# A change to a kernel

A Trainium2 kernel in raw Bass. Each change is traced through the code before it is run; then its result is given, and at the end why.

## The inputs

From the reference program:

~~~python
D_MODEL = 1024
BATCH = 1
SEQ = 512
DEPTH = 2
DEC_BATCH = 8
DEC_SEQ = 4
PAST_LEN = 256
PAGE_SIZE = 128
N_MIXERS = 2
CONV_EXPAND = 2
D_CONV = CONV_EXPAND * D_MODEL
CONV_WIDTH = 31
CONV_STATE = CONV_WIDTH - 1
N_HEADS = 16
HEAD_DIM = D_MODEL // N_HEADS
N_KV_GROUPS = 4
HEADS_PER_GROUP = N_HEADS // N_KV_GROUPS
D_ATTN = N_HEADS * HEAD_DIM
D_KV = N_KV_GROUPS * HEAD_DIM
CMP_BLOCK = 32
CMP_STRIDE = 16
CMP_HIDDEN = 2 * HEAD_DIM
SEL_BLOCK = 64
N_SELECT = 16
WINDOW = 512
N_BRANCH = 3
N_KV_SLOTS = 6
N_PAGED_SLOTS = 4
Q_BLOCK = 64
NSA_IN = 2 * D_ATTN + N_KV_SLOTS * D_KV + N_BRANCH * N_HEADS
N_CONV_LAYERS = (DEPTH + 1) // 2
N_NSA_LAYERS = DEPTH // 2
NORM_EPS = 1e-6
FORCE_SCORE = 1e4
kernel_name = "conformer_conv_nsa_hybrid_step"
_drawn_inputs = setup_inputs
def setup_inputs(seed: int = 0) -> dict:
    key = jax.random.key(seed)
    ks = jax.random.split(key, 24)
    nrm = lambda k, shape, sc: jax.random.normal(k, shape, jnp.float32) * sc
    n_pages = PAST_LEN // PAGE_SIZE
    n_used = DEC_BATCH * n_pages
    n_pool = (5 * n_used + 3) // 4
    perm = jax.random.permutation(ks[0], n_pool)
    page_table = perm[:n_used].reshape(DEC_BATCH, n_pages).astype(jnp.int32)
    win_keep = min(WINDOW, PAST_LEN)
    return {
        "x_prompt": nrm(ks[1], (BATCH, SEQ, D_MODEL), 1.0),
        "x_sample": nrm(ks[2], (DEC_BATCH, DEC_SEQ, D_MODEL), 1.0),
        "cache_kv": nrm(ks[3], (N_NSA_LAYERS, n_pool, PAGE_SIZE, N_PAGED_SLOTS, N_KV_GROUPS, HEAD_DIM), 1.0),
        "state_kv_win": nrm(ks[4], (N_NSA_LAYERS, DEC_BATCH, win_keep, 2, N_KV_GROUPS, HEAD_DIM), 1.0),
        "state_conv": nrm(ks[5], (N_CONV_LAYERS, DEC_BATCH, CONV_STATE, D_CONV), 0.5),
        "page_table": page_table,
        "norm_g": 1.0 + nrm(ks[6], (DEPTH, D_MODEL), 0.02),
        "final_norm_g": 1.0 + nrm(ks[7], (D_MODEL,), 0.02),
        "conv_w_in": nrm(ks[8], (N_CONV_LAYERS, D_MODEL, 3 * D_CONV), D_MODEL ** -0.5),
        "conv_dw_w": nrm(ks[9], (N_CONV_LAYERS, CONV_WIDTH, D_CONV), CONV_WIDTH ** -0.5),
        "conv_dw_b": nrm(ks[10], (N_CONV_LAYERS, D_CONV), 0.02),
        "conv_ln_g": 1.0 + nrm(ks[11], (N_CONV_LAYERS, D_CONV), 0.02),
        "conv_ln_b": nrm(ks[12], (N_CONV_LAYERS, D_CONV), 0.02),
        "conv_w_out": nrm(ks[13], (N_CONV_LAYERS, D_CONV, D_MODEL), D_CONV ** -0.5),
        "nsa_w_in": nrm(ks[14], (N_NSA_LAYERS, D_MODEL, NSA_IN), D_MODEL ** -0.5),
        "nsa_w_out": nrm(ks[15], (N_NSA_LAYERS, D_ATTN, D_MODEL), D_ATTN ** -0.5),
        "nsa_cmp_pe": nrm(ks[16], (N_NSA_LAYERS, 2, CMP_BLOCK, HEAD_DIM), 0.1),
        "nsa_cmp_w1": nrm(ks[17], (N_NSA_LAYERS, 2, CMP_BLOCK, HEAD_DIM, CMP_HIDDEN), (CMP_BLOCK * HEAD_DIM) ** -0.5),
        "nsa_cmp_w2": nrm(ks[18], (N_NSA_LAYERS, 2, CMP_HIDDEN, HEAD_DIM), CMP_HIDDEN ** -0.5),
    }
def setup_inputs(seed=0):
    import zlib
    import numpy as np
    out = dict(_drawn_inputs(seed))
    spreads = {}
    factors = {'final_norm_g': 2.865,
     'conv_dw_b': 3.995,
     'conv_ln_g': 7.023,
     'conv_ln_b': 8.0,
     'nsa_cmp_pe': 3.658}
    for name, (base, spread) in spreads.items():
        noise = np.random.default_rng([zlib.crc32(name.encode()), seed]).standard_normal(out[name].shape)
        drawn = base * np.exp(spread * noise) if base else spread * noise
        out[name] = jnp.asarray(drawn.astype(out[name].dtype))
    for name, factor in factors.items():
        out[name] = (out[name] * factor).astype(out[name].dtype)
    return out
~~~

## The kernel

This version passes the check below. Parts that the changes do not touch are left out, as marked.

~~~python
import numpy as np
import concourse.bass as bass
from concourse import mybir
from contextlib import ExitStack
F32 = mybir.dt.float32
F32R = mybir.dt.float32r
I32 = mybir.dt.int32
ACT = mybir.ActivationFunctionType
ALU = mybir.AluOpType
AX = mybir.AxisListType
P = 128
D = 1024
KT = D // P
NP_, NS_ = 512, 32
T = NP_ + NS_
TA = 256
TB = T - TA
Q = T // 4
SEQS, STEPS = 8, 4
DC = 2048
CT = DC // P
TAPS = 31
STATE = TAPS - 1
PTAPS = 12
PTAPS_LAST = 24
NSH = 4
NCG = 4
GW = NP_ + PTAPS_LAST - NSH
CSTEPS = TAPS - PTAPS + 1
EPS = 1e-6
HEADS, HD, GROUPS = 16, 64, 4
HPG = HEADS // GROUPS
PAST, PAGE = 256, 128
# ... lines 34 to 42 left out
VTOK = 2 * GROUPS * HD + GL
# ... lines 44 to 47 left out
BASE = 16512
def conv_steps_to(c):
    return CSTEPS * (c + 1) - (PTAPS_LAST - PTAPS if isinstance(c, int) and c == CT - 1 else 0)
def reaches(i, n):
    return not isinstance(i, int) or i >= n
SAMPLE_WIN = 8
def sample_unit(v):
    w, br = divmod(v, 2) if v < SAMPLE_WIN else (v - SAMPLE_WIN, 2)
    return w // 2, w % 2, br
def build(nc, io):
    ctx = ExitStack()
    with ctx:
        def at(name, shape, offset, dt=F32):
            return nc.alloc_sbuf_tensor_at(name, shape, dt, offset=offset)
        def sem(name):
            return ctx.enter_context(nc.semaphore(name))
        ROW = T * 4
        o = BASE
        X = at("X", [P, KT, T], o); o += KT * ROW
        SM = o; o += 12288
        HR = o; o += KT * ROW
# ... lines 69 to 71 left out
        NR = 229344 - 4 * ROW
        s = SM
        ones = at("ones", [P, P], s); s += P * 4
        ident = at("ident", [P, P], s); s += P * 4
        gains = at("gains", [P, 3, KT], s); s += 96
# ... lines 77 to 84 left out
        rstd4 = at("rstd4", [P, Q], NR + ROW)
        sq = at("sq", [P, 2, T], NR + 2 * ROW)
        Hh = at("Hh", [P, KT, T], HR, F32R)
        Xl = at("Xl", [P, KT, T], BASE, F32R)
        ringAh = at("ringAh", [P, 3, KT, P], W1R, F32R)
        diag = at("diag", [P, 2, PTAPS // NSH, NCG, 32], W1R + 3 * KT * P * 4)
        diag_last = at("diag_last", [P, PTAPS_LAST // NSH, NCG, 32], W1R)
        C = at("C", [P, CT, T], G0)
        s = G1
        Z1 = at("Z1", [P, CT, T], s); s += CT * ROW
        ringA = at("ringA", [P, 2, 3, KT, P], s); RINGA = s
        ringAl = at("ringAl", [P, 2, 3, KT, P], s, F32R)
        s += 2 * 3 * KT * P * 4
        VS = at("VS", [P, CT, SEQS, STATE + STEPS], s); s += CT * SEQS * (STATE + STEPS) * 4
        VP = at("VP", [P, 2, STATE + NP_], s); s += 2 * 2176
        sig = at("sig", [P, 2, T], s); s += 2 * ROW
        acc = at("acc", [P, NP_], s); s += NP_ * 4
        prod = at("prod", [P, 32, NS_], s); s += 32 * NS_ * 4
        wrep = at("wrep", [P, NCG, CT, 32], s); s += NCG * CT * 32 * 4
        istack = at("istack", [P, 32], s); s += 128
        G = at("G", [P, NCG, GW], s); s += NCG * GW * 4
# ... lines 106 to 111 stand in the diff
        s = VSR = RINGA + 2 * 3 * KT * P * 4
        ringE = at("ringE", [P, 3, KT, P], s); s += 3 * KT * P * 4
        BIAS = s
        bias = at("bias", [P, 2, NP_], s); s += 2 * NP_ * 4
        rowsel = at("rowsel", [NS_, 2, P], s)
        vcs = at("vcs", [P, GROUPS * HD], s); s += GROUPS * HD * 4
# ... lines 118 to 127 left out
        S = at("S", [P, 4, NP_], s); s += 4 * NP_ * 4
# ... lines 129 to 131 left out
        s = RINGA - 2048
        KTm = at("KTm", [P, 2, 2, T], s); s += 4 * ROW
        V = at("V", [P, 5, VTOK], s); s += 5 * VTOK * 4
        PTR = s
        PT = at("PT", [P, 2, NP_], s); s += 2 * NP_ * 4
# ... lines 137 to 184 left out
        one = at("one", [P, 1], s)
# ... lines 186 to 188 left out
        OS = at("OS", [P, 4, P], NR - 2048)
        gtmp = at("gtmp", [P, 2, 2, GL], NR - 2048)
        ps = ctx.enter_context(nc.psum_tensor("ps", [P, 8, 512], F32))
        def halves(i):
            return ((ps[:, 2 * i, 0:TA], slice(0, TA)), (ps[:, 2 * i + 1, 0:TB], slice(TA, T)))
# ... lines 194 to 197 left out
        def windows(ap, n):
            return bass.AP(ap.tensor, ap.offset, [list(ap.ap[0]), [1, NSH], [1, n]])
# ... lines 200 to 208 left out
        g_in = sem("g_in")
# ... lines 210 to 212 left out
        wC_in = [sem(f"wC_in{i}") for i in range(3)]
        store_p = sem("store_p")
        store_s = sem("store_s")
        stored = sem("stored")
        squared = sem("squared")
        sq_summed = sem("sq_summed")
        mean_sq = sem("mean_sq")
        inv_var = sem("inv_var")
        rstd_kept = sem("rstd_kept")
        rstd_ready = sem("rstd_ready")
        one_set = sem("one_set")
        h_ready = sem("h_ready")
        h1h_ready = sem("h1h_ready")
        h1l_ready = sem("h1l_ready")
        x_again = sem("x_again")
        wAh_ready = sem("wAh_ready")
        wAl_ready = sem("wAl_ready")
        diag_ready = sem("diag_ready")
        taps_done = sem("taps_done")
        ones_set = sem("ones_set")
        pads_set = sem("pads_set")
        gate_done = sem("gate_done")
        lin_done = sem("lin_done")
        z_done = sem("z_done")
# ... lines 237 to 240 left out
        v_ready = sem("v_ready")
# ... lines 242 to 251 left out
        wCh_ready = sem("wCh_ready")
        wCl_first = sem("wCl_first")
        wCl_ready = sem("wCl_ready")
# ... lines 255 to 323 left out
        ss_exp = sem("ss_exp")
        ss_step = sem("ss_step")
        ss_t = sem("ss_t")
# ... lines 327 to 332 stand in the diff
        x2_added = sem("x2_added")
        out2s_done = sem("out2s_done")
        x2s_added = sem("x2s_added")
# ... lines 336 to 346 left out
        def _(sp):
            for i in range(4):
                sp.dma_start(X[:, 2 * i:2 * i + 2], io["x"][:, 2 * i:2 * i + 2]).then_inc(x_in[i], 16)
            sp.dma_start(gains[:], io["gains"]).then_inc(gains_in, 16)
            def load_wA(c, par, turn):
                if turn is not None:
                    sp.wait_ge(z_done, c - 1)
# ... lines 354 to 357 left out
            for j in range(NCG):
                src = io["taps"][32 * j:32 * j + 32]
                n = CT * 32 - NSH + 1
                sp.dma_start(wrep[:, j].rearrange("p t k -> p (t k)")[:, 0:n], windows(src, n)).then_inc(wrep_in, 16)
            src = io["ident"][0:32, 0:32]
            sp.dma_start(istack[:], bass.AP(src.tensor, src.offset, [list(src.ap[0]), [0, NSH], [1, 32]])).then_inc(wrep_in, 16)
            load_wA(1, 1, None)
            sp.dma_start(VS[:], io["state"]).then_inc(state_in, 16)
# ... lines 366 to 377 stand in the diff
            load_wA(2, 0, 1)
            spread_taps(1, 1)
            load_wA(3, 1, 1)
            with sp.Fori(1, CT // 2 - 1) as j:
                spread_taps(2 * j, 0)
                load_wA(2 * j + 2, 0, j)
# ... lines 384 to 390 stand in the diff
                else:
                    sp.wait_ge(out1_done, n - 2)
                sp.dma_start(ringC[:, n % 3], io["w_c"][n]).then_inc(wC_in[n % 3], 16)
                if n == 2:
                    sp.dma_start(X[:], io["x"]).then_inc(x_again, 16)
                    sp.wait_ge(tail_kept, CT)
                    sp.dma_start(io["conv_p"], ctail[:]).then_inc(store_p, 16)
                    sp.wait_ge(v_ready, 2 * CT)
# ... lines 399 to 414 left out
            for n in range(3, FT):
# ... lines 416 to 422 left out
                if n == FT_KV + 3:
# ... lines 424 to 428 left out
                    sp.dma_start(io["v_new"][:, 0:4], V[:, 0:4, 0:2 * GROUPS * HD]).then_inc(stored, 16)
                    sp.dma_start(io["v_new"][0:NS_, 4], V[0:NS_, 4, 0:2 * GROUPS * HD]).then_inc(stored, 16)
# ... lines 431 to 454 left out
            for k in range(KT):
                sp.wait_ge(y_ready, k + 1)
                sp.dma_start(io["y"][:, k], X[:, k]).then_inc(stored, 16)
# ... lines 458 to 460 left out
        def _(pe):
            def add_up(bank, row, first, last, n=Q):
                for j in range(4):
                    mm = nc.tensor.matmul(ps[32 * j:32 * j + 32, bank, 0:n], ones[:, 0:32], row[:, n * j:n * j + n],
                                          start=first, stop=last)
                return mm
            def spread(bank, row4, n=Q):
                for j in range(4):
                    mm = nc.tensor.matmul(ps[:, bank + j, 0:n], ones[32 * j:32 * j + 1, :], row4[32 * j:32 * j + 1, 0:n],
                                          start=True, stop=True)
                return mm
            pe.wait_ge(ones_set, 1)
            for k in range(KT):
# ... lines 474 to 480 stand in the diff
                        mm = nc.tensor.matmul(dst, w, x[:, cols], start=begins, stop=ends)
                return mm
# ... lines 483 to 491 stand in the diff
            def add_to_mean(c):
                pe.wait_ge(conv_step, conv_steps_to(c))
                pe.wait_ge(pool_step, 7 * c + 7)
                add_up(0, C[:, c, :], c == 0, c == CT - 1).then_inc(c_summed, 1)
            def add_taps(c, diags):
                pe.wait_ge(diag_ready, c + 1)
                pe.wait_ge(g_in, 16 * NCG * (c + 1))
                if reaches(c, 1):
                    pe.wait_ge(conv_step, CSTEPS * c)
                for q, d in enumerate(diags):
                    for j in range(NCG):
                        mm = nc.tensor.matmul(ps[32 * j:32 * j + 32, 6], d[:, j, :], G[:, j, NSH * q:NSH * q + NP_],
                                              start=(q == 0), stop=(q == len(diags) - 1))
                mm.then_inc(taps_done, 1)
            def tile(c, par):
                if reaches(c, 1):
                    pe.wait_ge(sig_ready, c)
                project(c, par, 0, 0, gate_done)
                if reaches(c, 1):
                    add_taps(c - 1, [diag[:, 1 - par, q] for q in range(PTAPS // NSH)])
                    pe.wait_ge(v_ready, 2 * c)
                project(c, par, 1, 1, lin_done)
# ... lines 514 to 521 stand in the diff
                add_to_mean(c)
            add_taps(CT - 1, [diag_last[:, q] for q in range(PTAPS_LAST // NSH)])
            for c in range(9, CT):
                add_to_mean(c)
            pe.wait_ge(z_kept, CT)
            pe.wait_ge(mean_ready, 1)
            spread(4, mean4).then_inc(mean_ready, 1)
            pe.wait_ge(sig_ready, CT)
# ... lines 530 to 536 stand in the diff
                return split_product(halves(1 + (n + 1) % 3), ringCh[n % 3][:, k, :], ringCl[:, n % 3, k, :],
                                     Ch[:, k, :], Cl[:, k, :], k == 0, k == CT - 1)
            def sum_x(k):
                pe.wait_ge(squared, KT + CT + k + 1)
                add_up(0, sq[:, k % 2], k == 0, k == KT - 1).then_inc(sq_summed, 1)
            pe.wait_ge(wCh_ready, 2)
            pe.wait_ge(wCl_first, 2)
            for k in range(CT):
                pe.wait_ge(ch_ready, k + 1)
                pe.wait_ge(cl_ready, k + 1)
                for n in range(2):
                    mm = out1(n, k)
                    if k == CT - 1:
# ... lines 550 to 557 stand in the diff
                mm.then_inc(out1_done, 1)
                sum_x(n - 2)
            sum_x(KT - 2)
            sum_x(KT - 1)
            pe.wait_ge(rstd_kept, 3)
            spread(4, rstd4).then_inc(rstd_ready, 1)
            def f_part(n, k, pair, low):
                return split_product(halves(pair), ringEh[n % 2][:, k, :], ringEl[:, n % 3, k, :],
                                     Hh[:, k, :], low[:, k, :], k == 0, k == KT - 1)
# ... lines 567 to 648 left out
            for g in range(GROUPS):
                rows = slice(HD * (g % 2), HD * (g % 2) + HD)
# ... lines 651 to 671 left out
            for t in range(4):
                if t >= 1:
                    pe.wait_ge(cs_step, 9 * t - 8)
                for h in range(HEADS):
                    g, j = divmod(h, HPG)
                    rows = slice(HD * (g % 2), HD * (g % 2) + HD)
# ... lines 678 to 701 left out
            def transpose(i, u):
                t = u % 4
                pe.wait_ge(p_ready, 16 * i + u + 1)
                if u >= 2 or reaches(i, 1):
                    pe.wait_ge(pt_kept, 16 * i + u - 1)
                for k in range(t + 1):
                    mm = nc.tensor.transpose(ps[:, 4 + u % 2, P * k:P * k + P], weights_at(u)[:, P * k:P * k + P], ident[:])
                mm.then_inc(t_done, 1)
# ... lines 710 to 756 left out
            def sample_scores(v):
                gp, sg, br = sample_unit(v)
# ... lines 759 to 764 left out
                for q in range(4):
                    s_ = 4 * sg + q
                    rows = slice(32 * q, 32 * q + 32)
# ... lines 768 to 772 left out
                    nc.tensor.matmul(ps[rows, v % 2, 0:PAST], qblk[:, s_, gp, :], keys, start=True, stop=True)
                    mm = nc.tensor.matmul(ps[rows, v % 2, PAST:NKEY], qblk[:, s_, gp, :], KTm[:, br - 1, gp, NP_:T],
                                          start=True, stop=True)
                mm.then_inc(ss_done, 1)
            def sample_transpose(v):
                br = sample_unit(v)[2]
# ... lines 779 to 781 left out
                for k in range(1 if br == 0 else 2):
                    mm = nc.tensor.transpose(ps[:, 2 + v % 2, P * k:P * k + P], S[:, v % 4, P * k:P * k + P], ident[:])
                if br:
                    mm = nc.tensor.transpose(ps[0:NS_, 2 + v % 2, PAST:PAST + P], S[:, v % 4, PAST:NKEY], ident[:])
                mm.then_inc(ss_t, 1)
            def sample_pv(v):
                gp, sg, br = sample_unit(v)
                m = v // 2 if v < SAMPLE_WIN else v - 4
                pe.wait_ge(ss_pt, v + 1)
                if m >= 2:
                    pe.wait_ge(os_kept, m - 1)
# ... lines 793 to 817 stand in the diff
                        mm = nc.tensor.matmul(dst, w_o(n)[:, k, :], ZT[:, k, cols], start=(k == 0), stop=(k == KT - 1))
                return mm
            for v in range(16):
                n, quarter = divmod(v, 4)
                if v < 12:
                    sample_scores(v)
                if 2 <= v < 14:
# ... lines 825 to 830 stand in the diff
                    pe.wait_ge(wO_in[n], 16)
                    if n >= 2:
                        pe.wait_ge(x2_added, n - 1)
                mm = out2(n, range(2 * quarter, 2 * quarter + 2), [(ps[:, 6 + n % 2], slice(0, NP_))])
                if quarter == 3:
                    mm.then_inc(out2_done, 1)
            def sum_out(i):
                pe.wait_ge(squared, 2 * KT + CT + i + 1)
                add_up(7, sq2[:, i % 6], i == 0, i == KT - 1).then_inc(sq_summed, 1)
            pe.wait_ge(ss_ready, 12)
            for n in range(4, KT):
                pe.wait_ge(wO_in[n], 16)
                if n == 4:
                    out2(n, range(KT), halves(0)[:1])
                    pe.wait_ge(og_sample, 4)
                    mm = out2(n, range(KT), halves(0)[1:])
                else:
                    if n == 5:
                        pe.wait_ge(ss_pt, 12)
                    elif n == 6:
                        pe.wait_ge(os_kept, 8)
# ... lines 852 to 864 left out
            spread(2, rstd4).then_inc(rstd_ready, 1)
        @block.scalar
        def _(act):
            for k in range(KT):
                act.wait_ge(x_in[k // 2], 16)
                if k >= 2:
                    act.wait_ge(sq_summed, k - 1)
                nc.scalar.activation(sq[:, k % 2, :], X[:, k, :], ACT.Square).then_inc(squared, 1)
            act.wait_ge(one_set, 1)
            def root(n, cols=Q):
                nc.scalar.activation(scrap[:, 0:1], one[:], ACT.Sqrt)
                act.wait_ge(inv_var, n)
                nc.scalar.activation(rstd4[:, 0:cols], rstd4[:, 0:cols], ACT.Sqrt).then_inc(rstd_kept, 1)
            root(1)
            def high_wA(par, j):
                nc.scalar.activation(ringAh[:, j], ringA[:, par, j], ACT.Copy).then_inc(wAh_ready, 1)
# ... lines 881 to 883 left out
            for k in range(KT):
                act.wait_ge(h_ready, k + 1)
                nc.scalar.activation(Hh[:, k, :], X[:, k, :], ACT.Copy).then_inc(h1h_ready, 1)
            act.wait_ge(consts_in, 48)
            def tile(c, par, next_turn):
                act.wait_ge(gate_done, c + 1)
                if reaches(c, 2):
                    act.wait_ge(v_ready, 2 * c - 2)
                nc.scalar.activation(sig[:, par, 0:NP_].rearrange("p (b t) -> p b t", b=2), prompt_of(0), ACT.Sigmoid)
                nc.scalar.activation(sig[:, par, NP_:T], sample_of(0), ACT.Sigmoid).then_inc(sig_ready, 1)
                if next_turn is not None:
                    act.wait_ge(wA_in[1 - par], 16 * next_turn)
# ... lines 896 to 901 stand in the diff
                    act.wait_ge(conv_step, CSTEPS * c)
                nc.scalar.activation(tap_sum(1), VP[:, par, 1:1 + NP_], ACT.Copy, scale=tapc[:, par, 1:2]).then_inc(acc_set, 1)
                nc.scalar.activation(ctail[:, c, :], VP[:, par, NP_:NP_ + STATE], ACT.Copy).then_inc(tail_kept, 1)
                act.wait_ge(z_done, c + 1)
                nc.scalar.activation(Z1[:, c, 0:NP_].rearrange("p (b t) -> p b t", b=2), prompt_of(2), ACT.Silu)
                nc.scalar.activation(Z1[:, c, NP_:T], sample_of(2), ACT.Silu).then_inc(z_kept, 1)
                if next_turn is not None:
# ... lines 909 to 916 left out
            for n in range(2):
                act.wait_ge(wC_in[n], 16)
                if n == 1:
                    act.wait_ge(taps_done, CT)
                nc.scalar.activation(ringCh[n][:], ringC[:, n], ACT.Copy).then_inc(wCh_ready, 1)
# ... lines 922 to 933 stand in the diff
                nc.scalar.activation(ringCh[n % 3][:], ringC[:, n % 3], ACT.Copy).then_inc(wCh_ready, 1)
            for c in range(CT + 2):
                if c < CT:
                    act.wait_ge(scaled, c + 1)
                    nc.scalar.activation(C[:, c, :], C[:, c, :], ACT.Silu, scale=lng[:, c:c + 1],
                                         bias=lnb[:, c:c + 1]).then_inc(activated, 1)
                if c >= 2:
                    act.wait_ge(c_gated, c - 1)
                    nc.scalar.activation(Ch[:, c - 2, :], C[:, c - 2, :], ACT.Copy).then_inc(ch_ready, 1)
            def square_x(k):
                act.wait_ge(x_added, k + 1)
                act.wait_ge(sq_summed, KT + CT + k - 1)
                nc.scalar.activation(sq[:, k % 2, :], X[:, k, :], ACT.Square).then_inc(squared, 1)
            def high_wE(n):
                if n >= FT:
                    return
                act.wait_ge(wE_in[n % 3], 16 * (n // 3 + 1))
# ... lines 951 to 957 stand in the diff
            act.wait_ge(out1_done, 6)
            for n in range(2):
                high_wE(n)
# ... lines 961 to 964 left out
            for k in range(KT):
                act.wait_ge(h2_ready, k + 1)
                nc.scalar.activation(Hh[:, k, :], H2[:, k, :], ACT.Copy).then_inc(hh_ready, 1)
# ... lines 968 to 973 left out
            for i in range(5):
                rows = slice(0, P) if i < 4 else slice(P - NS_, P)
                act.wait_ge(tok_done, i + 1)
                nc.scalar.activation(V[0:rows.stop - rows.start, i, :].rearrange("p (b n) -> p b n", b=2),
                                     ps[rows, tok_bank(i):tok_bank(i) + 2, 0:VH], ACT.Copy).then_inc(v_kept, 1)
# ... lines 979 to 1051 left out
            def square_out(i, n):
                if i >= 6:
                    act.wait_ge(sq_summed, 2 * KT + CT + i - 5)
                nc.scalar.activation(sq2[:, i % 6], X[:, n, :], ACT.Square).then_inc(squared, 1)
# ... lines 1056 to 1071 left out
        def _(dve):
            nc.vector.memset(ones[:], 1.0).then_inc(ones_set, 1)
            nc.vector.memset(VP[:, :, 0:STATE], 0.0).then_inc(pads_set, 1)
            nc.vector.memset(one[:], 1.0).then_inc(one_set, 1)
            def inverse_variance(n, bank, count, done, cols=Q):
                dve.wait_ge(sq_summed, done)
                nc.vector.tensor_scalar(rstd4[:, 0:cols], ps[:, bank, 0:cols], 1.0 / count, EPS,
                                        ALU.mult, ALU.add).then_inc(mean_sq, 1)
                dve.wait_ge(mean_sq, n)
                nc.vector.reciprocal(rstd4[:, 0:cols], rstd4[:, 0:cols]).then_inc(inv_var, 1)
            def normalized(dst, src, gain, factor):
                return nc.vector.scalar_tensor_tensor(quarters(dst), quarters(src), gain, factor, ALU.mult, ALU.mult)
            def low_h1(k):
                dve.wait_ge(h1h_ready, k + 1)
                nc.vector.tensor_tensor(Xl[:, k, :], X[:, k, :], Hh[:, k, :].bitcast(F32), ALU.subtract).then_inc(h1l_ready, 1)
            inverse_variance(1, 7, D, KT)
# ... lines 1088 to 1094 stand in the diff
            dve.wait_ge(taps_in, 16)
            dve.wait_ge(state_in, 16)
            dve.wait_ge(pads_set, 1)
            def tile(c, par, dtaps=TAPS - PTAPS):
                if reaches(c, 2):
# ... lines 1100 to 1102 left out
                dve.wait_ge(lin_done, c + 1)
                if reaches(c, 2):
                    dve.wait_ge(tail_kept, c - 1)
                nc.vector.tensor_tensor(VP[:, par, STATE:].rearrange("p (b t) -> p b t", b=2), prompt_of(1),
                                        sig[:, par, 0:NP_].rearrange("p (b t) -> p b t", b=2),
                                        ALU.mult).then_inc(v_ready, 1)
                nc.vector.tensor_tensor(VS[:, c, :, STATE:], sample_of(1).rearrange("p (s t) -> p s t", s=SEQS),
                                        sig[:, par, NP_:T].rearrange("p (s t) -> p s t", s=SEQS),
                                        ALU.mult).then_inc(v_ready, 1)
                dve.wait_ge(tap_set, c + 1)
                dve.wait_ge(v_ready, 2 * c + 1)
                for k in range(dtaps):
                    src, w = VP[:, par, k:k + NP_], tapc[:, par, k:k + 1]
                    if k == 0:
                        nc.vector.tensor_scalar(tap_sum(0), src, w, tapc[:, par, TAPS:TAPS + 1], ALU.mult, ALU.add).then_inc(conv_step, 1)
                    elif k >= 2:
# ... lines 1119 to 1122 left out
                        nc.vector.scalar_tensor_tensor(tap_sum(k % 2), src, w, tap_sum(k % 2), ALU.mult, ALU.add).then_inc(conv_step, 1)
                dve.wait_ge(conv_step, CSTEPS * c + dtaps - 2)
                dve.wait_ge(taps_done, c + 1)
                nc.vector.tensor_tensor(tap_sum(1), tap_sum(1), ps[:, 6], ALU.add).then_inc(conv_step, 1)
                dve.wait_ge(conv_step, CSTEPS * c + dtaps)
                nc.vector.tensor_tensor(C[:, c, 0:NP_], tap_sum(0), tap_sum(1), ALU.add).then_inc(conv_step, 1)
# ... lines 1129 to 1137 left out
            nc.vector.tensor_scalar(mean4[:], ps[:, 0, 0:Q], 1.0 / DC, None, ALU.mult).then_inc(mean_ready, 1)
            dve.wait_ge(mean_ready, 2)
            dve.wait_ge(pool_step, 7 * CT)
            for c in range(CT):
                nc.vector.tensor_tensor(quarters(C[:, c, :]), quarters(C[:, c, :]), ps[:, 4:8, 0:Q],
                                        ALU.subtract).then_inc(centered, 1)
            inverse_variance(2, 0, DC, KT + CT)
            dve.wait_ge(rstd_ready, 2)
            dve.wait_ge(squared, KT + CT)
            def scale(c):
                nc.vector.tensor_tensor(quarters(C[:, c, :]), quarters(C[:, c, :]), ps[:, 0:4, 0:Q],
                                        ALU.mult).then_inc(scaled, 1)
            for c in range(CT + 4):
                if c < CT:
                    scale(c)
                if c >= 4:
                    dve.wait_ge(ch_ready, c - 3)
                    nc.vector.tensor_tensor(Cl[:, c - 4, :], C[:, c - 4, :], Ch[:, c - 4, :].bitcast(F32),
                                            ALU.subtract).then_inc(cl_ready, 1)
            def low_wC(n):
# ... lines 1158 to 1164 stand in the diff
                if n == 0:
                    dve.wait_ge(x_again, 16)
                dve.wait_ge(out1_done, n + 1)
                nc.vector.tensor_tensor(X[:, n, 0:NP_].rearrange("p (b t) -> p b t", b=2), prompt_of(1 + (n + 1) % 3),
                                        X[:, n, 0:NP_].rearrange("p (b t) -> p b t", b=2), ALU.add)
                nc.vector.tensor_tensor(X[:, n, NP_:T], sample_of(1 + (n + 1) % 3), X[:, n, NP_:T],
                                        ALU.add).then_inc(x_added, 1)
            inverse_variance(3, 0, D, 2 * KT + CT)
            dve.wait_ge(rstd_ready, 3)
# ... lines 1174 to 1180 left out
            def low_h(k):
                dve.wait_ge(hh_ready, k + 1)
                nc.vector.tensor_tensor(Hl[:, k, :], H2[:, k, :], Hh[:, k, :].bitcast(F32), ALU.subtract).then_inc(hl_ready, 1)
            for k in range(KT):
                normalized(H2[:, k, :], X[:, k, :], gains[:, 1, k:k + 1], ps[:, 4:8, 0:Q]).then_inc(h2_ready, 1)
# ... lines 1186 to 1188 left out
            for n in range(FT_KV):
# ... lines 1190 to 1195 left out
                if n < 4:
                    kv, gp = divmod(n, 2)
# ... lines 1198 to 1202 left out
                else:
                    b, gp = divmod(n - 4, 2)
                    nc.vector.tensor_copy(split(KTm[:, b, gp, 0:NP_]), prompt_of(n % 4))
                    nc.vector.tensor_copy(KTm[:, b, gp, NP_:T], sample_of(n % 4)).then_inc(kv_kept, 1)
# ... lines 1207 to 1216 left out
            for sg in range(2):
                nc.vector.tensor_tensor(gtmp[:, sg], ps[:, 2 + sg:3 + sg, 0:GL].to_broadcast([P, 2, GL]), headsel[:],
                                        ALU.mult).then_inc(grow_kept, 1)
            dve.wait_ge(grow_kept, 2)
            nc.vector.tensor_reduce(grow[:].rearrange("p a g b -> p (a g) b"),
                                    gtmp[:].rearrange("p a g (h b) -> p (a g) b h", b=3), AX.X, ALU.add).then_inc(grow_kept, 1)
# ... lines 1223 to 1229 left out
            for r in range(2):
                rows = slice(32 * r, 32 * r + 32)
# ... lines 1232 to 1234 left out
            nc.vector.tensor_copy(vcs[:], ps[:, 5, 0:GROUPS * HD]).then_inc(comp_kept, 1)
# ... lines 1236 to 1238 left out
            for gp in range(2):
                for r in range(2):
                    rows = slice(HD * r, HD * r + HD)
# ... lines 1242 to 1248 left out
            for t in range(4):
# ... lines 1250 to 1256 left out
                nc.vector.tensor_reduce(m16[:], Sh, AX.X, ALU.max).then_inc(cs_step, 1)
# ... lines 1258 to 1263 left out
                nc.vector.tensor_reduce(s16[:], Sh, AX.X, ALU.add).then_inc(cs_step, 1)
# ... lines 1265 to 1269 left out
                nc.vector.tensor_tensor(s16[:], s16[:], gates_c[:, t, :], ALU.mult).then_inc(cs_step, 1)
                dve.wait_ge(cs_step, 9 * t + 8)
                nc.vector.tensor_tensor(Sh, Sh, s16[:].unsqueeze(2).to_broadcast([P, HEADS, 32]),
                                        ALU.mult).then_inc(cs_step, 1)
# ... lines 1274 to 1280 left out
            def low_keys(b):
                dve.wait_ge(kh1_ready if b else kh_ready, 4)
                for r in (1, 0):
                    rows = slice(HD * r, HD * r + HD)
                    if r == 0:
                        dve.wait_ge(kl_ready, 4 * b + 2)
                    for half in (1, 0):
                        nc.vector.tensor_tensor(KL[r][HD * half:HD * half + HD, b, :, 0:NP_], KTm[rows, b, :, 0:NP_],
                                                KS[b][rows, r::2, :].bitcast(F32), ALU.subtract).then_inc(kl_ready, 1)
# ... lines 1290 to 1304 left out
            def normalize(i, u):
# ... lines 1306 to 1310 left out
                nc.vector.tensor_scalar(w, w, gsc[:, u:u + 1], gpair[:, t, r, b:b + 1],
                                        ALU.mult, ALU.mult).then_inc(p_ready, 1)
# ... lines 1313 to 1316 left out
            def gate_head(i, r):
                rows = slice(HD * r, HD * r + HD)
                dve.wait_ge(pv_done, 4 * i + 2 * r + 2)
                nc.vector.tensor_tensor(ZT[rows, i, 0:NP_], ps[rows, 6 + r, :], ZT[rows, i, 0:NP_], ALU.mult).then_inc(og, 1)
# ... lines 1321 to 1348 left out
            def sample_softmax_in(v):
                gp, sg, br = sample_unit(v)
# ... lines 1351 to 1356 left out
            def sample_softmax_out(v):
                gp, sg, br = sample_unit(v)
# ... lines 1359 to 1362 left out
                nc.vector.tensor_tensor(m16[:, v:v + 1], s16[:, v:v + 1], grow[:, sg, gp, br:br + 1], ALU.mult).then_inc(ss_step, 1)
                dve.wait_ge(ss_step, 3 * v + 2)
                nc.vector.tensor_scalar(S[:, v % 4, 0:n], S[:, v % 4, 0:n], m16[:, v:v + 1], None, ALU.mult).then_inc(ss_step, 1)
            def sample_copy(v):
                dve.wait_ge(ss_t, v + 1)
                if v >= 2:
                    dve.wait_ge(ss_pv, v - 1)
                if sample_unit(v)[2] == 0:
                    nc.vector.tensor_copy(PT[:, v % 2, 0:P], ps[:, 2 + v % 2, 0:P]).then_inc(ss_pt, 1)
                else:
                    nc.vector.tensor_copy(PT[:, v % 2, 0:PAST], ps[:, 2 + v % 2, 0:PAST])
                    nc.vector.tensor_copy(PT[0:NS_, v % 2, PAST:PAST + P], ps[0:NS_, 2 + v % 2, PAST:PAST + P]).then_inc(ss_pt, 1)
            def sample_keep(m):
                w = m % 4
                dve.wait_ge(ss_pv, 2 * m + 2 if m < 4 else m + 5)
                if m < 4:
                    nc.vector.tensor_copy(OS[:, w], ps[:, 4 + m % 2, 0:P]).then_inc(os_kept, 1)
                else:
                    dve.wait_ge(os_kept, w + 1)
# ... lines 1382 to 1391 stand in the diff
                op.then_inc(og_sample, 1)
            def add_out(n):
                dve.wait_ge(out2_done, n + 1)
                if n < 4:
                    nc.vector.tensor_tensor(X[:, n, 0:NP_], ps[:, 6 + n % 2], X[:, n, 0:NP_], ALU.add).then_inc(x2_added, 1)
                else:
                    pair = (n - 4) % 3
                    nc.vector.tensor_tensor(split(X[:, n, 0:NP_]), prompt_of(pair), split(X[:, n, 0:NP_]), ALU.add)
                    nc.vector.tensor_tensor(X[:, n, NP_:T], sample_of(pair), X[:, n, NP_:T], ALU.add).then_inc(x2_added, 1)
            for v in range(2 * KT):
# ... lines 1402 to 1407 left out
                if 3 <= v < 15:
                    if v - 3 >= SAMPLE_WIN:
# ... lines 1410 to 1419 left out
            nc.vector.tensor_tensor(X[:, 0:4, NP_:T], ps[:, 6, 0:4 * NS_].rearrange("p (k t) -> p k t", k=4),
                                    X[:, 0:4, NP_:T], ALU.add).then_inc(x2s_added, 1)
            add_out(KT - 1)
            inverse_variance(4, 7, D, 3 * KT + CT)
            dve.wait_ge(rstd_ready, 4)
            dve.wait_ge(x2_added, KT)
            for k in range(KT):
                normalized(X[:, k, :], X[:, k, :], gains[:, 2, k:k + 1], ps[:, 2:6, 0:Q]).then_inc(y_ready, 1)
        @block.gpsimd
        def _(pool):
            def tile(c, par):
                pool.wait_ge(v_ready, 2 * c + 2)
# ... lines 1432 to 1440 left out
                nc.gpsimd.tensor_tensor(prod[:, TAPS, :], ones[:, 0:NS_],
                                        tapc[:, par, TAPS:TAPS + 1].to_broadcast([P, NS_]), ALU.mult).then_inc(pool_step, 1)
# ... lines 1443 to 1447 left out
                nc.gpsimd.tensor_tensor(C[:, c, NP_:T], prod[:, 0, :], prod[:, 1, :], ALU.add).then_inc(pool_step, 1)
            pool.wait_ge(ones_set, 1)
            def diagonals(c, par, ptaps=PTAPS):
                if ptaps == PTAPS_LAST:
                    pool.wait_ge(gate_done, CT)
                elif reaches(c, 2):
                    pool.wait_ge(taps_done, c - 1)
                n = ptaps // NSH
                dst = diag[:, par] if ptaps == PTAPS else diag_last[:]
                w = wrep[:, :, c, TAPS - ptaps:TAPS:NSH].rearrange("p j q -> p q j").unsqueeze(3)
                nc.gpsimd.tensor_tensor(dst, istack[:].unsqueeze(1).unsqueeze(1).to_broadcast([P, n, NCG, 32]),
                                        w.to_broadcast([P, n, NCG, 32]), ALU.mult).then_inc(diag_ready, 1)
            def low_wA(c, par, j):
                pool.wait_ge(wAh_ready, 3 * c + j + 1)
                nc.gpsimd.tensor_tensor(ringAl[:, par, j], ringA[:, par, j], ringAh[:, j].bitcast(F32),
                                        ALU.subtract).then_inc(wAl_ready, 1)
            def tile_and_next(c, par):
                low_wA(c + 1, 1 - par, 0)
                low_wA(c + 1, 1 - par, 1)
# ... lines 1467 to 1474 stand in the diff
            tile_and_next(1, 1)
            with pool.Fori(1, CT // 2 - 1) as j:
                tile_and_next(2 * j, 0)
                tile_and_next(2 * j + 1, 1)
# ... lines 1479 to 1486 stand in the diff
                pool.wait_ge(activated, c + 1)
                nc.gpsimd.tensor_tensor(C[:, c, :], C[:, c, :], Z1[:, c, :], ALU.mult).then_inc(c_gated, 1)
            for n in range(2):
# ... lines 1490 to 1510 left out
            def head(i, r):
                rows, other = slice(HD * r, HD * r + HD), slice(HD - HD * r, 2 * HD - HD * r)
# ... lines 1513 to 1518 left out
                nc.gpsimd.tensor_copy(QS[r][rows, :], QT[rows, i, 0:NP_]).then_inc(qh_set, 1)
# ... lines 1520 to 1528 left out
                nc.gpsimd.tensor_tensor(bias[:, r, :], dist[:], slopes[:, i, r:r + 1].to_broadcast([P, NP_]),
                                        ALU.mult).then_inc(bias_set, 1)
            def compressed(i):
# ... lines 1532 to 1536 left out
                if not reaches(i, 1):
                    nc.gpsimd.memset(PT[HD:P, 0, :], 0.0).then_inc(pt_zeroed, 1)
                    pool.wait_ge(pt_zeroed, 1)
                nc.gpsimd.tensor_copy(PT[0:HD, 0, :], PCT[:, i, :]).then_inc(pc_set, 1)
# ... lines 1541 to 1567 left out
    for gp in range(2):
# ... lines 1569 to 1571 left out
        for sg in range(2):
# ... lines 1573 to 1578 left out
    row = np.zeros((NS_, 2, P), np.float32)
    for sg in range(2):
# ... lines 1581 to 1584 left out
def kernel(x_prompt, x_sample, cache_kv, state_kv_win, state_conv, page_table, norm_g, final_norm_g,
# ... lines 1586 to 1637 left out
    for n, a in arrays.items():
        io[n] = nc.dram_tensor(f"in_{n}", a.shape, mybir.dt.from_np(a.dtype), kind="ExternalInput").ap()
    for n, shape in outs.items():
        io[n] = nc.dram_tensor(f"out_{n}", shape, F32, kind="ExternalOutput").ap()
# ... lines 1642 to 1661 left out
~~~

## The check

Each version is built for the chip and then run in the instruction-level simulator with its race detector on. The run must end, and the outputs must be finite and agree with the reference within bounds. A version can fail by a data race, a semaphore race, a deadlock, NaN or inf, wrong values, a read of memory that it has not written, or a refusal by the build. The simulator fills memory that was never written with NaN and refuses most reads of bytes that still belong to an earlier tile.

## Change 1, to the kernel above

~~~diff
--- before.py
+++ after.py
@@ -106,6 +106,7 @@
         assert s <= 229344
         Ch = at("Ch", [P, CT, T], G1, F32R)
         Cl = at("Cl", [P, CT, T], G0, F32R)
+        sqc = at("sqc", [P, 4, T], RINGA + 2 * 3 * KT * P * 4 + 17408)
         ringC = at("ringC", [P, 3, CT, P], RINGA)
         ringCl = at("ringCl", [P, 3, CT, P], RINGA, F32R)
         ringCh = [at(f"ringCh{i}", [P, CT, P], o, F32R) for i, o in enumerate((HR, W1R, W1R + CT * P * 4))]
@@ -327,6 +328,7 @@
         ss_pt = sem("ss_pt")
         ss_pv = sem("ss_pv")
         os_kept = sem("os_kept")
+        os_t = sem("os_t")
         og_sample = sem("og_sample")
         og = sem("og")
         out2_done = sem("out2_done")
@@ -366,12 +368,12 @@
             sp.dma_start(ident[:], io["ident"]).then_inc(consts_in, 16)
             sp.dma_start(lng[:], io["lng"]).then_inc(consts_in, 16)
             sp.dma_start(lnb[:], io["lnb"]).then_inc(consts_in, 16)
-            def spread_taps(c, par, ptaps=PTAPS):
+            def spread_taps(c, par, ptaps=PTAPS, strips=range(NCG)):
                 sp.wait_ge(v_ready, 2 * c + 1)
                 if reaches(c, 1):
                     sp.wait_ge(taps_done, c)
                 k0, width = TAPS - ptaps, NP_ + ptaps - NSH
-                for j in range(NCG):
+                for j in strips:
                     src = VP[32 * j:32 * j + 32, par, k0:k0 + width]
                     sp.dma_start(G[:, j, 0:width], windows(src, width)).then_inc(g_in, 16)
             spread_taps(0, 0)
@@ -384,7 +386,7 @@
                 spread_taps(2 * j + 1, 1)
                 load_wA(2 * j + 3, 1, j)
             spread_taps(CT - 2, 0)
-            spread_taps(CT - 1, 1, PTAPS_LAST)
+            spread_taps(CT - 1, 1, PTAPS_LAST, range(0, 2))
             for n in range(KT):
                 if n < 3:
                     sp.wait_ge(z_done, CT)
@@ -474,7 +476,10 @@
                 pe.wait_ge(squared, k + 1)
                 add_up(7, sq[:, k % 2], k == 0, k == KT - 1).then_inc(sq_summed, 1)
             pe.wait_ge(rstd_kept, 1)
-            spread(0, rstd4).then_inc(rstd_ready, 1)
+            for j in range(4):
+                mm = nc.tensor.matmul(ps[:, 6 + j // 2, Q * (j % 2):Q * (j % 2) + Q], ones[32 * j:32 * j + 1, :],
+                                      rstd4[32 * j:32 * j + 1, :], start=True, stop=True)
+            mm.then_inc(rstd_ready, 1)
             def split_product(dst_of, wh, wl, xh, xl, first, last):
                 for w, x, begins, ends in ((wh, xh, first, False), (wh, xl, False, False), (wl, xh, False, last)):
                     for dst, cols in dst_of:
@@ -483,9 +488,6 @@
             def project(c, par, j, pair, done):
                 pe.wait_ge(wAl_ready, 3 * c + j + 1)
                 for k in range(KT):
-                    if j == 0 and not reaches(c, 1):
-                        pe.wait_ge(h1h_ready, k + 1)
-                        pe.wait_ge(h1l_ready, k + 1)
                     mm = split_product(halves(pair), ringAh[:, j, k, :], ringAl[:, par, j, k, :],
                                        Hh[:, k, :], Xl[:, k, :], k == 0, k == KT - 1)
                 mm.then_inc(done, 1)
@@ -514,8 +516,20 @@
                 if reaches(c, 1):
                     pe.wait_ge(z_kept, c)
                 project(c, par, 2, 2, z_done)
-            pe.wait_ge(h_ready, KT)
-            for c in range(CT):
+            def first_tile():
+                for k in range(KT):
+                    pe.wait_ge(h1h_ready, k + 1)
+                    pe.wait_ge(h1l_ready, k + 1)
+                    for j in range(2):
+                        if k == 0:
+                            pe.wait_ge(wAl_ready, j + 1)
+                        mm = split_product(halves(j), ringAh[:, j, k, :], ringAl[:, 0, j, k, :],
+                                           Hh[:, k, :], Xl[:, k, :], k == 0, k == KT - 1)
+                        if k == KT - 1:
+                            mm.then_inc(gate_done if j == 0 else lin_done, 1)
+                project(0, 0, 2, 2, z_done)
+            first_tile()
+            for c in range(1, CT):
                 tile(c, c % 2)
             pe.wait_ge(sig_ready, CT)
             for c in range(9):
@@ -530,7 +544,7 @@
             pe.wait_ge(v_ready, 2 * CT)
             for c in range(CT):
                 pe.wait_ge(squared, KT + c + 1)
-                add_up(0, sq[:, c % 2], c == 0, c == CT - 1).then_inc(sq_summed, 1)
+                add_up(0, sqc[:, c % 4], c == 0, c == CT - 1).then_inc(sq_summed, 1)
             pe.wait_ge(rstd_kept, 2)
             spread(0, rstd4).then_inc(rstd_ready, 1)
             def out1(n, k):
@@ -550,8 +564,10 @@
                         mm.then_inc(out1_done, 1)
             for n in range(2, KT):
                 pe.wait_ge(wCh_ready, n + 1)
-                pe.wait_ge(wCl_ready, n - 1)
-                if n >= 3:
+                if n == 2:
+                    pe.wait_ge(wCl_first, 3)
+                else:
+                    pe.wait_ge(wCl_ready, n - 2)
                     pe.wait_ge(x_added, n - 2)
                 for k in range(CT):
                     mm = out1(n, k)
@@ -793,25 +809,25 @@
                 elif br == 0:
                     pe.wait_ge(pt_kept, 128)
                 out = ps[:, 4 + m % 2]
+                if m >= 6:
+                    pe.wait_ge(og_sample, m - 5)
                 if br == 0:
-                    nc.tensor.matmul(out[:, 0:P], vcs[:, gp * P:(gp + 1) * P], PT[:, v % 2, 0:P],
+                    nc.tensor.matmul(out[:, 0:P], PT[:, v % 2, 0:P], vcs[:, gp * P:(gp + 1) * P],
                                      start=True, stop=False).then_inc(ss_pv, 1)
                     return
                 vnew = (br - 1) * GROUPS * HD + gp * P
-                for q in range(4):
-                    s_, cols = 4 * sg + q, slice(32 * q, 32 * q + 32)
-                    for c in range(2):
+                for c in range(2):
+                    for q in range(4):
+                        s_ = 4 * sg + q
                         vals = (cache_sel[:, s_, c, PAST + gp * P:PAST + gp * P + P] if br == 1
                                 else cache_win[:, s_, (2 + c) * PAST + gp * P:(2 + c) * PAST + gp * P + P])
-                        nc.tensor.matmul(out[:, cols], vals, PT[:, v % 2, P * c + 32 * q:P * c + 32 * q + 32],
+                        nc.tensor.matmul(out[32 * q:32 * q + 32, 0:P], PT[:, v % 2, P * c + 32 * q:P * c + 32 * q + 32], vals,
                                          start=(br == 2 and c == 0), stop=False)
-                    if br == 2:
-                        mm = nc.tensor.matmul(out[:, cols], V[0:NS_, 4, vnew:vnew + P],
-                                              PT[0:NS_, v % 2, PAST + 32 * q:PAST + 32 * q + 32], start=False, stop=True)
-                if br == 1:
-                    mm = nc.tensor.matmul(out[:, 0:P], V[0:NS_, 4, vnew:vnew + P], PT[0:NS_, v % 2, PAST:PAST + P],
-                                          start=False, stop=True)
-                mm.then_inc(ss_pv, 1)
+                nc.tensor.matmul(out[:, 0:P], PT[0:NS_, v % 2, PAST:PAST + P], V[0:NS_, 4, vnew:vnew + P],
+                                 start=False, stop=True).then_inc(ss_pv, 1)
+            def sample_turn(w):
+                pe.wait_ge(os_kept, w + 5)
+                nc.tensor.transpose(ps[:, 4 + w % 2, P:2 * P], OS[:, w], ident[:]).then_inc(os_t, 1)
             def out2(n, ks, dst_of):
                 for k in ks:
                     for dst, cols in dst_of:
@@ -825,6 +841,8 @@
                     sample_transpose(v - 2)
                 if 3 <= v < 15:
                     sample_pv(v - 3)
+                if v - 4 >= SAMPLE_WIN:
+                    sample_turn(v - 4 - SAMPLE_WIN)
                 if v == 0:
                     pe.wait_ge(og, 16)
                 if quarter == 0:
@@ -896,6 +914,13 @@
                     high_wA(1 - par, 0)
                     act.wait_ge(lin_done, c + 1)
                     high_wA(1 - par, 1)
+                if next_turn is None:
+                    act.wait_ge(v_ready, 2 * c + 1)
+                    act.wait_ge(taps_done, c)
+                    width = NP_ + PTAPS_LAST - NSH
+                    for j in range(2, NCG):
+                        src = VP[32 * j:32 * j + 32, par, TAPS - PTAPS_LAST:TAPS - PTAPS_LAST + width]
+                        act.dma_start(G[:, j, 0:width], windows(src, width)).then_inc(g_in, 16)
                 act.wait_ge(v_ready, 2 * c + 2)
                 act.wait_ge(tap_set, c + 1)
                 if reaches(c, 1):
@@ -922,12 +947,14 @@
             act.wait_ge(z_kept, CT)
             for c in range(CT):
                 act.wait_ge(centered, c + 1)
-                if c >= 2:
-                    act.wait_ge(sq_summed, KT + c - 1)
-                nc.scalar.activation(sq[:, c % 2, :], C[:, c, :], ACT.Square).then_inc(squared, 1)
+                if c >= 4:
+                    act.wait_ge(sq_summed, KT + c - 3)
+                nc.scalar.activation(sqc[:, c % 4, :], C[:, c, :], ACT.Square).then_inc(squared, 1)
             root(2)
             nc.scalar.activation(scrap[:, 1:2], one[:], ACT.Silu)
             def high_wC(n):
+                if n == 3:
+                    act.wait_ge(wCl_first, 3)
                 if n >= 3:
                     act.wait_ge(out1_done, n - 2)
                 act.wait_ge(wC_in[n % 3], 16 * (n // 3 + 1))
@@ -951,7 +978,6 @@
                 if n >= 2:
                     act.wait_ge(f_done, n - 1)
                 nc.scalar.activation(ringEh[n % 2][:], ringE[:, n % 3], ACT.Copy).then_inc(wEh_ready, 1)
-            high_wC(2)
             for n in range(3, KT):
                 high_wC(n)
                 square_x(n - 3)
@@ -1088,7 +1114,9 @@
             dve.wait_ge(rstd_ready, 1)
             dve.wait_ge(gains_in, 16)
             for k in range(KT):
-                normalized(X[:, k, :], X[:, k, :], gains[:, 0, k:k + 1], ps[:, 0:4, 0:Q]).then_inc(h_ready, 1)
+                x2 = X[:, k, :].rearrange("p (b t) -> p b t", b=2)
+                nc.vector.scalar_tensor_tensor(x2, x2, gains[:, 0, k:k + 1], ps[:, 6:8, 0:2 * Q],
+                                               ALU.mult, ALU.mult).then_inc(h_ready, 1)
                 if k >= 1:
                     low_h1(k - 1)
             low_h1(KT - 1)
@@ -1158,7 +1186,6 @@
                 dve.wait_ge(wCh_ready, n + 1)
                 nc.vector.tensor_tensor(ringCl[:, n % 3], ringC[:, n % 3], ringCh[n % 3][:].bitcast(F32),
                                         ALU.subtract).then_inc(wCl_ready, 1)
-            low_wC(2)
             for n in range(KT):
                 if n + 3 < KT:
                     low_wC(n + 3)
@@ -1382,10 +1409,10 @@
                     nc.vector.tensor_tensor(OS[:, w], ps[:, 4 + m % 2, 0:P], OS[:, w], ALU.add).then_inc(os_kept, 1)
             def sample_gate(w):
                 gp, sg = divmod(w, 2)
-                dve.wait_ge(os_kept, w + 5)
+                dve.wait_ge(os_t, w + 1)
                 for r in range(2):
                     rows = slice(HD * r, HD * r + HD)
-                    o4 = OS[rows, w].rearrange("p (s r j t) -> p r j s t", s=4, r=2, j=HPG)
+                    o4 = ps[rows, 4 + w % 2, P:2 * P].rearrange("p (s r j t) -> p r j s t", s=4, r=2, j=HPG)
                     zt = ZT[rows, HPG * gp:HPG * gp + HPG, NP_ + 16 * sg:NP_ + 16 * sg + 16]
                     zt = zt.rearrange("p j (s t) -> p j s t", s=4)
                     op = nc.vector.tensor_tensor(zt, o4[:, r], zt, ALU.mult)
@@ -1467,8 +1494,10 @@
                 diagonals(c, par)
                 tile(c, par)
                 low_wA(c + 1, 1 - par, 2)
-            for j in range(3):
-                low_wA(0, 0, j)
+            low_wA(0, 0, 0)
+            low_wA(0, 0, 1)
+            pool.wait_ge(h1l_ready, KT - 2)
+            low_wA(0, 0, 2)
             pool.wait_ge(state_in, 16)
             pool.wait_ge(wrep_in, 16 * (NCG + 1))
             tile_and_next(0, 0)
@@ -1479,8 +1508,12 @@
             tile_and_next(CT - 2, 0)
             diagonals(CT - 1, 1, PTAPS_LAST)
             tile(CT - 1, 1)
-            for n in range(2):
-                pool.wait_ge(wCh_ready, n + 1)
+            for n in range(3):
+                pool.wait_ge(wCh_ready, min(n + 1, 2))
+                if n == 2:
+                    pool.wait_ge(wC_in[2], 16)
+                    nc.gpsimd.tensor_copy(ringCh[2][:], ringC[:, 2]).then_inc(wCh_ready, 1)
+                    pool.wait_ge(wCh_ready, 3)
                 nc.gpsimd.tensor_tensor(ringCl[:, n], ringC[:, n], ringCh[n][:].bitcast(F32),
                                         ALU.subtract).then_inc(wCl_first, 1)
             for c in range(CT):
~~~

### Trace

1. Hunks in order.
- `sqc` [P,4,T] at RINGA+24576+17408; semaphore `os_t`.
- SP `spread_taps` gains `strips`; the last tile sends strips 0 and 1 only.
- The first rstd spread goes to banks 6 and 7, two quarters each.
- `project` loses its h1 waits; `first_tile` interleaves j=0 and j=1 (banks 0–3).
- The PE sum of squares reads `sqc[:, c % 4]`.
- PE waits for n=2 move to `wCl_first` 3, later ones to `wCl_ready` n-2.
- `sample_pv` swaps operands; `sample_turn` transposes OS into banks 4/5, columns P:2P.
- ACT sends strips 2 and 3, squares into `sqc`, and drops `high_wC(2)`; DVE drops `low_wC(2)`.
- DVE norm 1 reads banks 6:8; `sample_gate` reads PSUM.
- Pool waits `h1l_ready` before `low_wA(0,0,2)`, and makes ringCh[2] and ringCl[2].

2. Where does `sqc` lie? VS takes 16·8·34·4 = 17408 bytes, so `sqc` starts at VP. It is 4·2176 = 8704 bytes, exactly VP (4352) plus sig (4352). VS and acc are untouched. The ACT writes wait on `centered`, which follows every conv_step, hence every DVE read of VP and sig. The G copies from VP precede `taps_done` through `g_in`. ACT's own tail reads precede its last `z_kept` increment, which `act.wait_ge(z_kept, CT)` waits for ahead of the squares. Tenants of that space in lines 118–127 are left out; those loaded after `out1_done` come later than all squares.

3. Square ring: c=4 waits `sq_summed` KT+1, the sum of c=0; c=15 waits KT+12, the sum of c=11, also slot 3. PE waits `squared` KT+c+1. The counts agree. `square_x(0)` uses the old `sq`, last read in norm 1, and waits KT+CT-1.

4. Split strips at c=15. SP sends 2·16 and ACT 2·16, so `g_in` reaches 16·4·16 = 1024, as `add_taps(15)` asks. Could ACT's increments feed the wait for 960 early? ACT first meets `act.wait_ge(taps_done, c)` with c=15, incremented by `add_taps(14)` after that very wait. The same line protects G. VP reads span 7+3+532 = 542, the row end. ACT's calls of `tile` are left out, but a `next_turn` of None fits the last tile. Its taps_done 15 needs `conv_step` only of tile 13 and earlier, so no cycle forms.

5. First spread, values. Quarters 0,1 go to bank 6 columns 0–271, quarters 2,3 to bank 7. `x2` is [P,2,272] against `ps[:, 6:8, 0:272]`: the same token order, one PSUM input. Bank 7's sums were read before `rstd_kept` 1. The second `start=True` in a bank clears bits, not data, and nothing accumulates. Bank 6 is next written by `add_taps(0)`, after `first_tile` has waited `h1l_ready` 8, which DVE posts after its eighth normalization. The dropped `h_ready` wait is covered.

6. The same spread, bank conflict. Stationary rows 32j give four row tiles; j=0 and j=1 now write bank 6 on all quadrants, 136 columns, back to back. The Trainium skill's PSUM page says that TensorE writes from different row tiles of one tiling mode into one bank × quadrant raise `PSUM_COLLISION`, and that software must keep them apart. The other spreads give each j its own bank. Program order starts and ends the matmuls in order but does not keep them from overlapping, so the hazard on silicon stands open. For the simulator, both writes come from one engine's queue on disjoint columns; whether it flags row tiles is not shown by any line. This is the main remaining risk.

7. `first_tile` at k=0: j=0 waits wAl 1, j=1 waits wAl 2, into banks 0,1 and 2,3, separate accumulation groups. At k=7 each posts its own done. Pool posts two lows, waits h1l 6, then the third; h1l rests on DVE and ACT, not on Pool or PE's later work. `project(0,0,2,2)` waits wAl 3. ACT overwrites ringAh[0] after `gate_done` 1 and ringAh[1] after `lin_done` 1, so the interleaved reads have ended.

8. ringCh[2] spans W1R+8192 to 16384, over ringAh[2] and diag. Is Pool early? It waits `wC_in[2]` 16; SP issues that load after `z_done` CT, past the PE reads of ringAh[2] and of diag in `add_taps(14)`. diag_last lies in the first 3072 bytes, under ringCh[1], which ACT guards with taps_done CT. Pool's subtraction waits `wCh_ready` 3 for its own copy, which meets the skill's rule about Pool cores. Copying fp32 to F32R in SBUF on Pool is an ordinary operand pair.

9. `wCh_ready` now has two writers. Pool waits 2 (ACT's two), adds the third, then waits 3. ACT's fourth follows `act.wait_ge(wCl_first, 3)`, posted after Pool's third. No wait can be met by a different increment. `wCl_ready` is DVE's only: n=3 gives 1, and PE waits n-2 = 1; n=7 gives 5, waited 5. ACT's n=5 waits wC_in[2] 32, loaded after out1_done 3. Pool reaches n=2 without needing `activated`, so nothing circular arises.

10. `sample_pv` values. For each q, lhsT PT[128 keys, 32 rows], rhs vals[128,128], output 32 rows × 128 features. This is the transpose of the old product. For br=2, c=0 starts quadrant q and c=1 adds there; no other quadrant is cleared. The last K=32 matmul adds all rows. For br=0/1, the m-th bank is started once by br=0 and added to by br=1. `sample_keep` treats OS elementwise, and `sample_turn` restores features to partitions, so `o4` keeps its column split s·r·j·t = 4·2·4·4 = 128.

11. Banks 4/5. Turn(w) waits `os_kept` w+5, the keep of m=w+4 in that same bank. Gate(w) reads after `os_t` w+1. The next write there, m=w+6, waits `og_sample` m-5 = w+1. For w=2, the bank's earlier gate(0) was waited by pv of m=6. Later `out2` n=6 uses banks 4,5 with os_kept 8 only, but n=4 already waited og_sample 4 on the same queue.

12. Cycle check. At v=12 PE runs transpose(10), pv(9), then turn(0); at v=13 pv(10), m=6, waits og_sample 1, after turn(0). Turn(3) at v=15 follows pv(11) at v=14. DVE must not enter gate(0) before softmax_out(10) and copy(9). That call order, lines 1402–1419, is left out; keep(4) already needs pv(8) of PE trip 11, where those steps belong to about the same DVE trip. No printed line shows a cycle.

13. Weighing. Counts, spaces and layouts agree in every printed place. The open points are the two row tiles sharing banks 6 and 7 in the first spread, a possible bank conflict, and the unseen position of `sample_gate` in the DVE loop, a possible hang. The riskiest new access that closes is the gate's PSUM read, closed by `pe.wait_ge(og_sample, m - 5)`. The forecast is a pass, with the row-tile conflict as the leading alternative.

Verdict before the run: it passes the check (chance of passing: 66 in 100).

### Result

The version failed with a data race.

~~~text
PsumBankConflict: PSUM bank conflict (core 0): PE WRITE(ps) and the earlier PE WRITE(ps) both use PSUM bank 6, partitions 0-31, and nothing orders them: the earlier instruction is PE instruction #33 and engine PE is only synchronized with PE instructions through #32. PSUM collision: two Tensor Engine matmuls from different row tiles (stationary operands at SBUF partitions 0 and 32, tiling mode 32x128) write the same PSUM bank quadrant (partitions 0-127 and 0-127) without ordering. The PE array runs different row tiles of one tiling mode concurrently; on trn2 this is NRT error 1004 (PSUM_COLLISION) at 4 or more fp32 columns per matmul and silently wrong sums at 1-2 columns.
Prior Instruction I-943 :  PE Matmult wait:S[rstd_kept]>=1 out=[dt.float32@ps_set+3072:[[4096, 128], [1, 136]]] in=[dt.float32@rstd4_59_set:[[136, 1], [1, 136]], dt.float32@ones_50_set:[[128, 1], [1, 128]]] start_tensor_calc=True stop_tensor_calc=True tile_size=(32, 128) tile_position=(0, 0) 
Current Instruction I-944 :  PE Matmult out=[dt.float32@ps_set+3208:[[4096, 128], [1, 136]]] in=[dt.float32@rstd4_59_set+4352:[[136, 1], [1, 136]], dt.float32@ones_50_set+4096:[[128, 1], [1, 128]]] start_tensor_calc=True stop_tensor_calc=True tile_size=(32, 128) tile_position=(32, 0) 
~~~

## Trying a fix

Step 6 found this. Instruction #32 (I-943) is the first spread's j=0, row tile 0, bank 6 at offset 3072; I-944 is j=1, row tile 32, at 3208, with no wait between. Bank 7 repeats it for j=2, 3. Banks 4 to 7 give each quarter its own.

~~~diff
--- before.py
+++ after.py
@@ -477,8 +477,5 @@
                 add_up(7, sq[:, k % 2], k == 0, k == KT - 1).then_inc(sq_summed, 1)
             pe.wait_ge(rstd_kept, 1)
-            for j in range(4):
-                mm = nc.tensor.matmul(ps[:, 6 + j // 2, Q * (j % 2):Q * (j % 2) + Q], ones[32 * j:32 * j + 1, :],
-                                      rstd4[32 * j:32 * j + 1, :], start=True, stop=True)
-            mm.then_inc(rstd_ready, 1)
+            spread(4, rstd4).then_inc(rstd_ready, 1)
             def split_product(dst_of, wh, wl, xh, xl, first, last):
                 for w, x, begins, ends in ((wh, xh, first, False), (wh, xl, False, False), (wl, xh, False, last)):
@@ -1115,7 +1112,5 @@
             dve.wait_ge(gains_in, 16)
             for k in range(KT):
-                x2 = X[:, k, :].rearrange("p (b t) -> p b t", b=2)
-                nc.vector.scalar_tensor_tensor(x2, x2, gains[:, 0, k:k + 1], ps[:, 6:8, 0:2 * Q],
-                                               ALU.mult, ALU.mult).then_inc(h_ready, 1)
+                normalized(X[:, k, :], X[:, k, :], gains[:, 0, k:k + 1], ps[:, 4:8, 0:Q]).then_inc(h_ready, 1)
                 if k >= 1:
                     low_h1(k - 1)
~~~

Each row tile of the first spread now writes its own bank, and banks 0 to 3 stay free for `first_tile`. Its third projection writes banks 4 and 5 only after `h1h_ready` 8 and `h1l_ready` 8, which follow all eight normalizations; bank 6 comes later still. Counts are unchanged. The early stop may hide a later fault, chiefly a hang from the unseen place of `sample_gate` in the DVE loop, so a pass is likely but not certain. Chance of passing: 80 in 100.

The patched version passed the check.

The run confirms that giving each row tile its own bank clears the report and that no hang follows; the patched version was not run on a chip. This cures the fault. It gives up the packing into banks 6 and 7 and the `x2` view, and keeps banks 0 to 3 free for `first_tile`. A completion wait between the row tiles of each bank would also do. The cause's "Instruction #32 (I-943)" is wrong: the message says "the earlier instruction is PE instruction #33", and #32 is the last one synchronized.

## Why change 1 failed

Two row tiles of one tiling mode may not write one PSUM bank × quadrant unless the first has completed. The Trainium skill's PSUM page says this, and that software must keep the order; disjoint columns do not help, since the collision goes by bank and quadrant. Before the change, `spread` wrote `ps[:, bank + j, 0:n]`, one bank for each j. The hazard is one of the silicon too: the page reports error 1004 at four or more fp32 columns. This kernel was not run on a chip.

The trace in hindsight. Step 6 found the fault, then set it aside: "whether it flags row tiles is not shown by any line". The check as stated lists data races, and the cited page says that the hardware collides and software must synchronize. Step 6 had itself said that program order does not keep the matmuls from overlapping. The printed loop has no wait between j=0 and j=1, which was enough to forecast a failure. Step 13 repeated the demotion and forecast a pass.

Step 5's value check holds.

Step 13 also left open a possible hang at the unseen position of `sample_gate`. The patched version leaves that code as it was and ran to the end.

To carry over. When a change packs matmul outputs into fewer PSUM banks, compare the start partitions of the stationary operands: two row tiles of one tiling mode writing one bank × quadrant need a completion wait or an explicit drain between them, whatever their columns and even on one queue.
